# A change to a kernel

A Trainium2 kernel in raw Bass. Each change is traced through the code before it is run; then its result is given, and at the end why.

## The inputs

From the reference program:

~~~python
D_MODEL = 1024
BATCH = 1
SEQ = 256
DEPTH = 2
CHUNK = 64
N_MIXERS = 2
N_SSM_LAYERS = (DEPTH + N_MIXERS - 1) // N_MIXERS
N_ATTN_LAYERS = DEPTH // N_MIXERS
SSM_GROUP = 16
SSM_GROUPS = D_MODEL // SSM_GROUP
SSM_STATE = 64
DT_MIN = 1e-3
DT_MAX = 1e-1
DIFF_HEAD_DIM = 64
DIFF_HEADS = D_MODEL // (2 * DIFF_HEAD_DIM)
V_HEAD_DIM = 2 * DIFF_HEAD_DIM
ROPE_THETA = 10000.0
Q_BLOCK = 128
N_EXPERT_GROUPS = 4
EXPERTS_PER_GROUP = 8
TOP_K = 2
D_EXPERT = D_MODEL // 4
EPS = 1e-6
kernel_name = "hybrid_s5_diffattn_hiermoe_stream"
_drawn_inputs = setup_inputs
def setup_inputs(seed: int = 0) -> dict:
    key = jax.random.key(seed)
    ks = jax.random.split(key, 32)
    f32 = jnp.float32
    def nrm(k, shape, scale):
        return jax.random.normal(k, shape, f32) * scale
    NA, NB, L = N_SSM_LAYERS, N_ATTN_LAYERS, DEPTH
    G, P, HG = SSM_GROUPS, SSM_STATE, SSM_GROUP
    NG, NE, F = N_EXPERT_GROUPS, EXPERTS_PER_GROUP, D_EXPERT
    D = D_MODEL
    n_idx = jnp.arange(P, dtype=f32)
    return {
        'x': nrm(ks[0], (BATCH, SEQ, D), 1.0),
        'norm_mix_g': 1.0 + nrm(ks[1], (L, D), 0.02),
        'norm_ffn_g': 1.0 + nrm(ks[2], (L, D), 0.02),
        'final_norm_g': 1.0 + nrm(ks[3], (D,), 0.02),
        'ssm_w_in': nrm(ks[4], (NA, D, D), D ** -0.5),
        'ssm_lam_re': -0.5 + nrm(ks[5], (NA, G, P), 0.01),
        'ssm_lam_im': math.pi * n_idx + nrm(ks[6], (NA, G, P), 0.01),
        'ssm_log_dt': jax.random.uniform(ks[7], (NA, G), f32, math.log(DT_MIN), math.log(DT_MAX)),
        'ssm_b_re': nrm(ks[8], (NA, G, P, HG), (0.5 / HG) ** 0.5),
        'ssm_b_im': nrm(ks[9], (NA, G, P, HG), (0.5 / HG) ** 0.5),
        'ssm_c_re': nrm(ks[10], (NA, G, HG, P), (0.5 / P) ** 0.5),
        'ssm_c_im': nrm(ks[11], (NA, G, HG, P), (0.5 / P) ** 0.5),
        'ssm_d': nrm(ks[12], (NA, D), 1.0),
        'ssm_w_glu': nrm(ks[13], (NA, D, 2 * D), D ** -0.5),
        'attn_w_qkv': nrm(ks[14], (NB, D, 3 * D), D ** -0.5),
        'attn_lambda_q1': nrm(ks[15], (NB, DIFF_HEAD_DIM), 0.1),
        'attn_lambda_k1': nrm(ks[16], (NB, DIFF_HEAD_DIM), 0.1),
        'attn_lambda_q2': nrm(ks[17], (NB, DIFF_HEAD_DIM), 0.1),
        'attn_lambda_k2': nrm(ks[18], (NB, DIFF_HEAD_DIM), 0.1),
        'attn_subln_g': 1.0 + nrm(ks[19], (NB, V_HEAD_DIM), 0.02),
        'attn_w_o': nrm(ks[20], (NB, D, D), D ** -0.5),
        'moe_w_router_group': nrm(ks[21], (L, D, NG), D ** -0.5),
        'moe_b_router_group': nrm(ks[22], (L, NG), 0.01),
        'moe_w_router_expert': nrm(ks[23], (L, D, NG, NE), D ** -0.5),
        'moe_b_router_expert': nrm(ks[24], (L, NG, NE), 0.01),
        'moe_w_gate': nrm(ks[25], (L, NG, NE, D, F), D ** -0.5),
        'moe_w_up': nrm(ks[26], (L, NG, NE, D, F), D ** -0.5),
        'moe_w_down': nrm(ks[27], (L, NG, NE, F, D), F ** -0.5),
    }
def setup_inputs(seed=0):
    import zlib
    import numpy as np
    out = dict(_drawn_inputs(seed))
    spreads = {}
    factors = {'final_norm_g': 3.013, 'ssm_lam_re': 8.0, 'attn_subln_g': 3.108}
    for name, (base, spread) in spreads.items():
        noise = np.random.default_rng([zlib.crc32(name.encode()), seed]).standard_normal(out[name].shape)
        drawn = base * np.exp(spread * noise) if base else spread * noise
        out[name] = __import__('jax').numpy.asarray(drawn.astype(out[name].dtype))
    for name, factor in factors.items():
        out[name] = (out[name] * factor).astype(out[name].dtype)
    return out
~~~

## The kernel

This version passes the check below. Parts that the changes do not touch are left out, as marked.

~~~python
import math
from contextlib import ExitStack
import numpy as np
import concourse.bass as bass
from concourse import mybir
F32 = mybir.dt.float32
I32 = mybir.dt.int32
BF16 = mybir.dt.bfloat16
ALU = mybir.AluOpType
ACT = mybir.ActivationFunctionType
AX = mybir.AxisListType
P = 128
D = 1024
T = 256
TT = T // P
KD = D // P
EPS = 1e-6
SB = 4
M = T // SB
PAIRS = 32
PC = 32
OCT = 8
H = 8
DH = 64
CHUNK = 64
NG, NE, FE = 4, 8, 256
E = NG * NE
QE = 4
NQ = E // QE
SLOTS = 32
MAXPASS = T // SLOTS
UNIT = 4096
UNITS = 6
SLOTN = 8
TURNS = (0, 1, 6, 7, 2, 4, 3, 5)
ITEMS = 32
NO = -1.0e30
C_ID = 0
C_BEFORE = C_ID + P
C_ONES = C_BEFORE + P
C_SLOT = C_ONES + P
C_SKIP = C_SLOT + T + SLOTS
C_ROPE = C_SKIP + PC
C_STEP = C_ROPE + TT * 4 * 32
C_UPTO = C_STEP + NQ * 7
C_TURN = C_UPTO + 9 * 8
C_N = C_TURN + 1
def constants():
# ... lines 49 to 61 left out
    c[:, C_STEP:C_STEP + NQ * 7] = np.tile(SLOTS * np.arange(1, 8), NQ)
# ... lines 63 to 65 left out
def spread(ap, axis, n):
    a = ap.unsqueeze(axis)
    shape = list(a.shape)
    shape[axis] = n
    return a.to_broadcast(shape)
def build(nc, a, out):
    with ExitStack() as ctx:
        ctx.enter_context(nc.allow_non_contiguous_dma(reason="short runs of the small parameters"))
        def sb(name, shape, dt=F32):
            return ctx.enter_context(nc.sbuf_tensor(name, shape, dt))
        def sem(name):
            return ctx.enter_context(nc.semaphore(name))
# ... lines 78 to 88 left out
        ps = ctx.enter_context(nc.psum_tensor("ps", [P, 8, 512], F32))
        ident = con[:, C_ID:C_ID + P]
        before = con[:, C_BEFORE:C_BEFORE + P]
        ones = con[:, C_ONES:C_ONES + P]
        def part(off, n):
            return work[:, off:off + n]
        Fw = part(0, 4096).rearrange("p (r c) -> p r c", r=PAIRS)
        W2 = part(4096, 8192).rearrange("p (i r c) -> p i r c", i=2, r=PAIRS)
        X = part(12288, 64 * M).rearrange("p (o i r m) -> p o i r m", o=PAIRS // OCT, i=2, r=OCT)
# ... lines 98 to 136 left out
        o = 0
        xg = part(o, 1024).rearrange("p (k s) -> p k s", k=KD)
        o += 1024
        sel = part(o, 128).bitcast(BF16).rearrange("p (a s) -> p a s", a=TT)
        o += 128
        scw = part(o, 256).rearrange("p (a s) -> p a s", a=TT)
        o += 256
        sil = part(o, 256)
        o += 256
        hid = part(o, 256)
        o += 256
        hidT = part(o, 256)
        o += 256
        swT = part(o, 256)
        o += 256
        kept = part(o, MAXPASS * 512).rearrange("p (n c) -> p n c", n=MAXPASS)
        o += MAXPASS * 512
        lgT = sil
        lowest = part(o, 1024)
        o += 1024
        parts = [v.bitcast(BF16).rearrange("p (a k q) -> p a k q", a=TT, k=KD)
                 for v in (hT[:, 0:4, :].rearrange("p k t -> p (k t)"), hT[:, 4:8, :].rearrange("p k t -> p (k t)"), lowest)]
        yy = part(o, 1024)
        o += 1024
        lg = part(o, 72).rearrange("p (a n) -> p a n", a=TT)
# ... lines 162 to 210 left out
        y_done, g_ready = sem("y_done"), sem("g_ready")
        glu_done, sig_ready, glu_prod = sem("glu_done"), sem("sig_ready"), sem("glu_prod")
        logits_turned, logits_kept = sem("logits_turned"), sem("logits_kept")
        logits_done, gate_sub, gate_exp, mask_ready, pos_done, cum_ready = (
            sem(n) for n in ("logits_done", "gate_sub", "gate_exp", "mask_ready", "pos_done", "cum_ready"))
        sel_ready, scw_ready, gathered, xg_ready = (sem(n) for n in ("sel_ready", "scw_ready", "gathered", "xg_ready"))
        gate_done, gu_done, sil_ready, hid_ready, turned, kept_ready = (
            sem(n) for n in ("gate_done", "gu_done", "sil_ready", "hid_ready", "turned", "kept_ready"))
        down_done, y0_ready, y1_ready, scat0, scat1 = (
            sem(n) for n in ("down_done", "y0_ready", "y1_ready", "scat0", "scat1"))
        back_ready, down_ready, x_new = sem("back_ready"), sem("down_ready"), sem("x_new")
        qkv_done, qkv_kept, v_kept, qk_turned, qkT_ready = (
            sem(n) for n in ("qkv_done", "qkv_kept", "v_kept", "qk_turned", "qkT_ready"))
        lam_sum, lam_exp = sem("lam_sum"), sem("lam_exp")
        scores_done, peak_ready, exp_ready, att_ready, att_turned, attT_ready, av_done = (
            sem(n) for n in ("scores_done", "peak_ready", "exp_ready", "att_ready", "att_turned", "attT_ready", "av_done"))
        osq, ovar, oroot, o_ready, o_turned, oT_ready, wo_done = (
# ... lines 228 to 230 left out
        win = [v.rearrange("p (k n) -> p k n", k=KD) for v in places]
        pairs = [v.rearrange("p (e k f) -> p e k f", e=2, k=KD) for v in places]
        downs = [v.rearrange("p (e k n) -> p e k n", e=2, k=2) for v in places]
        def slot_of(i):
            return TURNS[i % SLOTN]
        def landing(i):
            slot = slot_of(i)
            return landed[slot], 16 * (i // SLOTN + (2 if slot < UNITS else 1))
        def unit(l, q, j):
            return 56 * l + 6 * q + j
        total_S = [ps[:, 2 * tt:2 * tt + 2, :].rearrange("p b n -> p (b n)") for tt in range(TT)]
        MOST = 2 * MAXPASS * NQ
        def passes_of(eng, l, q):
            return (eng.value_load(cum[l][0:1, q + NQ:q + NQ + 1], min_val=0, max_val=MOST),
                    eng.value_load(cum[l][0:1, q:q + 1], min_val=1, max_val=MAXPASS))
        def passes_through(eng, l, q=NQ - 1):
            return eng.value_load(cum[l][0:1, NQ + q + 1:NQ + q + 2], min_val=1, max_val=MOST)
        def first_item(eng, l):
            return 0 if l == 0 else eng.value_load(cum[0][0:1, 2 * NQ:2 * NQ + 1], min_val=1, max_val=MOST) + 1
        def stack(copy, half, n):
            quad, j = n // 4, n % 4
            ups = ps[:, 2 * half:2 * half + 2, :].rearrange("p b n -> p (b n)").rearrange("p (c m s) -> p c m s", c=KD // 2, s=SB)
            dst = U4[32 * j:32 * j + 32, :, :].rearrange("p (c a) m -> p c a m", a=4)[:, 4 * half:4 * half + 4, quad, :]
            return copy(dst, ups[32 * quad:32 * quad + 32, :, :, SB - 1 - j])
        def table_of(o):
            pr = slice(OCT * o, OCT * o + OCT)
            high = lambda i: spread(turns8[:, i, :, pr].rearrange("p n r -> p r n"), 3, 8)
            low = lambda i: spread(turns[:, i, 0:8, pr].rearrange("p n r -> p r n"), 2, 8)
            place = lambda i: table[:, i, pr, :].rearrange("p r (h l) -> p r h l", h=8)
            return high, low, place
        block = ctx.enter_context(nc.Block())
        @block.sync
        def _(sp):
            sp.dma_start(x[:], a["x"].rearrange("b (a p) d -> p (b a) d", p=P)).then_inc(s_x, 16)
            sp.dma_start(con[:], a["con"]).then_inc(s_con, 16)
            def columns(i, w, c0, kp):
                u = i if i < UNITS else slot_of(i)
                src = w.rearrange("(p k) n -> p k n" if kp else "(k p) n -> p k n", k=KD)
                sp.dma_start(win[u], src[:, :, c0:c0 + 512]).then_inc(landed[u], 16)
# ... lines 270 to 280 left out
            def whole(l, q, j):
                i = unit(l, q, j)
                here, _ = landing(i)
                name = ("moe_w_gate", "moe_w_up", "moe_w_down")[j // 2]
                w = a[name][l].rearrange("g e r c -> (g e) (r c)")
                e0 = QE * q + 2 * (j % 2)
                src = w[e0:e0 + 2, :].rearrange("e (p n) -> p e n", p=P)
                sp.dma_start(places[slot_of(i)].rearrange("p (e n) -> p e n", e=2), src).then_inc(here, 16)
# ... lines 289 to 309 left out
            def stream(l):
                for q in range(1, NQ):
                    through = passes_through(sp, l, q - 1)
                    for j in range(2 if q == 1 else 0, 6):
                        if j in (0, 1):
                            if j == 0:
                                before = passes_through(sp, l, q - 2)
                            sp.wait_ge(down_done, before * 2 + 1)
                        elif j in (2, 3):
                            sp.wait_ge(gate_done, through)
                        else:
                            sp.wait_ge(gu_done, through)
                        whole(l, q, j)
            sp.wait_ge(cum_ready, 1)
            stream(0)
            before, total = passes_through(sp, 0, NQ - 2), passes_through(sp, 0)
            for c in range(6):
                if c < 2:
                    sp.wait_ge(down_done, before * 2 + 1)
                elif c < 4:
                    sp.wait_ge(gate_done, total)
                else:
                    sp.wait_ge(gu_done, total)
                columns(unit(0, NQ, c), a["attn_w_qkv"][0], 512 * c, True)
            sp.wait_ge(down_done, total * 2 + 1)
            sp.wait_ge(s_att, 80)
            for c in range(2):
# ... lines 337 to 351 left out
            def gain(i, src):
                pool.dma_start(gains[:, i % 2, :], src.partition_broadcast(P)).then_inc(s_gain, 16)
            def pool_link(ins, n):
                ins.then_inc(pstep, 1)
                pool.wait_ge(pstep, n)
# ... lines 357 to 409 left out
            def split(l):
                for i in range(2):
                    pool.wait_ge(part_ready, 3 * l + i + 1)
                    pool.tensor_tensor(xr[:], xr[:], parts[i], ALU.subtract).then_inc(rest_ready, 1)
# ... lines 414 to 423 left out
        def _(act):
            def dma(dst, src, s):
                act.dma_start(dst, src).then_inc(s, 16)
# ... lines 427 to 430 left out
            def square(tt, src):
                act.activation(xr[:, tt, :, :].rearrange("p k q -> p (k q)"), src, ACT.Square,
                               accum_out=small[:, 8 + tt:9 + tt]).then_inc(squares, 1)
            def norm(i, added, first, both):
                if i > 0:
                    act.activation(small[:, 40:41], con[:, C_TURN:C_TURN + 1], ACT.Sqrt)
                for tt in range(TT):
                    if i in (2, 4):
                        if tt == 0:
                            act.wait_ge(scat1, first)
                        elif i == 2:
                            act.wait_ge(x_new, 1)
                        square(tt, total_S[tt])
                    else:
                        act.wait_ge(added, both if tt else first)
                        square(tt, x[:, tt, :])
                act.wait_ge(var_ready, i + 1)
                act.activation(small[:, 12:14], small[:, 10:12], ACT.Sqrt).then_inc(root_ready, 1)
                if i < 4:
                    act.wait_ge(hT_psum, i + 1)
                    for b in range(4):
                        act.copy(hT[:, 2 * b:2 * b + 2, :].rearrange("p k t -> p (k t)"),
                                 ps[:, (4 if i else 0) + b, :]).then_inc(hT_ready, 1)
            act.sem_inc(kept_ready, 1)
            norm(0, s_x, 16, 16)
            act.wait_ge(s_con, 16)
            act.wait_ge(s_lam, 64)
            act.activation(small[0:32, 2:4], small[0:32, 0:2], ACT.Exp).then_inc(dt_ready, 1)
            act.wait_ge(er_ready, 1)
            act.activation(lam[:, 4, :], lam[:, 2, :], ACT.Exp).then_inc(sin_ready, 1)
# ... lines 461 to 464 left out
            for i in range(2):
                act.copy(Cc[:, i, :, :].rearrange("p r c -> p (r c)"), ps[:, 4 + i, :]).then_inc(c_ready, 1)
            act.wait_ge(lam_psum, 8)
            for o in range(PAIRS // OCT):
                act.copy(decay[o].rearrange("p (r m) -> p r m", r=OCT)[:, :, 1:M],
                         spread(ps[:, 7, OCT * o:OCT * o + OCT], 2, M - 1)).then_inc(decay_ready, 1)
            def first(o):
                for i in range(2):
                    for g in range(2):
                        h = slice(64 * g, 64 * g + 64)
                        act.copy(W1[h, i, :, 0, 16 * g:16 * g + 16], Bb[h, i, OCT * o:OCT * o + OCT, :]).then_inc(w1_first, 1)
            def own(half):
                act.wait_ge(k_ready, half + 1)
                for j in range(SB):
                    for r in range(4):
                        kps = ps[32 * r:32 * r + 32, 6 + half, :].rearrange("p (q n) -> p q n", q=KD // 2)
                        dst = Fw[32 * j:32 * j + 32, 16 * half:16 * half + 16, :].rearrange("p (q a) n -> p q a n", a=4)
                        act.copy(dst[:, :, r, 32 * (3 - j):P], kps[:, :, 0:32 * (j + 1)]).then_inc(f_ready, 1)
            act.wait_ge(u_done, 4)
            act.wait_ge(normed, 2)
            for n in range(16):
                stack(act.copy, 0, n).then_inc(u4_ready, 1)
            act.wait_ge(bbar_ready, 1)
            act.wait_ge(cleared, 3)
            first(0)
            act.wait_ge(u_done, 8)
            for n in range(16):
                stack(act.copy, 1, n).then_inc(u4_ready, 1)
            for o in range(PAIRS // OCT):
                act.wait_ge(w1_turned, o + 1)
# ... lines 495 to 517 left out
            def moe(l):
                act.wait_ge(logits_turned, l + 1)
                act.copy(lgT[0:NG + E, :], ps[0:NG + E, 4, 0:T]).then_inc(logits_kept, 1)
                act.copy(parts[0], xr[:]).then_inc(part_ready, 1)
                act.wait_ge(gate_sub, 2 * l + 1)
                act.activation(rt[:, 8:16], rt[:, 8:16], ACT.Exp).then_inc(gate_exp, 1)
                act.wait_ge(gate_sub, 2 * l + 2)
                act.activation(rt[:, 128:144], rt[:, 128:144], ACT.Exp).then_inc(gate_exp, 1)
                for i in range(2):
                    act.wait_ge(rest_ready, 2 * l + i + 1)
                    act.copy(parts[i + 1], xr[:]).then_inc(part_ready, 1)
                act.wait_ge(cum_ready, l + 1)
                act.wait_ge(gathered, 2 * first_item(act, l) + 2)
                act.copy(xg[:, 4:8, :].rearrange("p k s -> p (k s)"), ps[:, 5, :]).then_inc(xg_ready, 1)
                for q in range(NQ):
                    n0, passes = passes_of(act, l, q)
                    with act.Fori(0, passes) as p:
                        n = n0 + p
                        act.wait_ge(gu_done, n + 1)
                        act.wait_ge(hid_ready, n + 1)
                        act.activation(sil, ps[:, 6, 0:256], ACT.Silu).then_inc(sil_ready, 1)
                        act.wait_ge(turned, n + 2)
                        act.wait_ge(scat1, n0 + 1)
                        act.copy(kept[:, bass.ds(p, 1), :].rearrange("p n c -> p (n c)"), ps[:, 7, :]).then_inc(kept_ready, 1)
                        act.wait_ge(gathered, 2 * n + 2 * l + 4)
                        act.copy(xg[:, 4:8, :].rearrange("p k s -> p (k s)"), ps[:, 5, :]).then_inc(xg_ready, 1)
                    with act.Fori(0, passes) as p:
                        n = n0 + p
                        act.wait_ge(kept_ready, n0 + passes + 1)
                        act.wait_ge(scat1, n + 1)
                        act.copy(swT, kept[:, bass.ds(p, 1), 256:512].rearrange("p n c -> p (n c)")).then_inc(back_ready, 1)
                        act.wait_ge(down_done, 2 * n + 2)
                        act.wait_ge(scat0, n + 1)
                        act.copy(yy[:, 0:512], ps[:, 7, :]).then_inc(y0_ready, 1)
                return passes_through(act, l)
            norm(1, mixed, 2, 4)
            total = moe(0)
            for n, name in enumerate(("q1", "k1", "q2", "k2")):
                dma(lam4[:, n, :], a["attn_lambda_" + name][0].partition_broadcast(P), s_att)
            dma(subg, a["attn_subln_g"][0].partition_broadcast(P), s_att)
            norm(2, scat1, total + 1, total + 1)
            act.wait_ge(lam_sum, 1)
            act.activation(asm[:, 2:4], asm[:, 0:2], ACT.Exp).then_inc(lam_exp, 1)
            def keep_v(tt):
                for c in range(4, 6):
                    act.wait_ge(qkv_done, 6 * tt + c + 1)
                    act.copy(vv[:, tt, 512 * c - 2048:512 * c - 1536], ps[:, c if tt == 0 else c % 2, :]).then_inc(v_kept, 1)
            def keep_qk(tt, c):
                act.wait_ge(qk_turned, 4 * tt + c + 1)
                act.copy(qk[:, 4 * c:4 * c + 4, tt * P:(tt + 1) * P],
                         ps[:, (6 if tt == 0 else 2) + c % 2, :].rearrange("p (h t) -> p h t", h=4)).then_inc(qkT_ready, 1)
            def soft(g):
# ... lines 570 to 581 left out
            def keep_att(g):
                act.wait_ge(att_turned, g + 1)
                if g >= 2:
                    act.wait_ge(av_done, g - 1)
                act.copy(atT[:, g % 2, :], ps[:, groups[g][4], :]).then_inc(attT_ready, 1)
            def keep_o(n):
                act.wait_ge(av_done, (1, 2, 4, 6)[n])
                act.copy(osb[n // 2][:, 512 * (n % 2):512 * (n % 2) + 512], ps[:, (7, 7, 6, 7)[n], :]).then_inc(osq, 1)
            def root_o(b):
                act.wait_ge(ovar, b + 1)
                act.activation(asm[:, 32 + 8 * b:40 + 8 * b], asm[:, 16 + 8 * b:24 + 8 * b], ACT.Sqrt).then_inc(oroot, 1)
            def keep_oT(b, c, bank):
                act.wait_ge(o_turned, 2 * b + c + 1)
                act.copy(oT[:, 4 * c:4 * c + 4, b * P:(b + 1) * P],
                         ps[:, bank, :].rearrange("p (h t) -> p h t", h=4)).then_inc(oT_ready, 1)
# ... lines 597 to 629 left out
        def _(dve):
            count = [0]
            def link(ins):
                count[0] += 1
                ins.then_inc(dstep, 1)
                dve.wait_ge(dstep, count[0])
            TTo, TS, STT, RED = dve.tensor_tensor, dve.tensor_scalar, dve.scalar_tensor_tensor, dve.tensor_reduce
            def norm(i):
                dve.wait_ge(squares, 2 * i + 2)
                TS(small[:, 10:12], small[:, 8:10], 1.0 / D, EPS, ALU.mult, ALU.add).then_inc(var_ready, 1)
                dve.wait_ge(root_ready, i + 1)
                link(dve.reciprocal(small[:, 14:16], small[:, 12:14]))
                if i == 0:
                    dve.wait_ge(s_gain0, 16)
                else:
                    dve.wait_ge(s_gain, 16 * i)
                for tt in range(TT):
                    if i < 4:
                        STT(xr[:, tt, :, :], x[:, tt, :].rearrange("p (q k) -> p k q", k=KD), small[:, 14 + tt:15 + tt],
                            gains[:, i % 2, :].rearrange("p (q k) -> p k q", k=KD), ALU.mult, ALU.mult).then_inc(normed, 1)
                    else:
                        STT(xr[:, tt, :, :].rearrange("p k q -> p (k q)"), total_S[tt], small[:, 14 + tt:15 + tt],
                            gains[:, i % 2, :], ALU.mult, ALU.mult).then_inc(final_ready, 1)
            dve.sem_inc(hid_ready, 1)
            norm(0)
            L = lambda n: lam[:, n, :]
            V = lambda n: lam2[:, n, :]
# ... lines 657 to 661 left out
            MAGIC = 1.5 * 2.0 ** 23
# ... lines 663 to 670 left out
            PI_IN = 3.1415925
# ... lines 672 to 695 left out
            TP = ps[:, 6, 0:192].rearrange("p (n r) -> p n r", n=6)
# ... lines 697 to 709 left out
            def cmul(dst, n, v, w):
                s = [t1[:, 128 * k:128 * k + 32 * n].rearrange("p (n r) -> p n r", n=n) for k in range(4)]
                TTo(s[0], v(0), w(0), ALU.mult)
                TTo(s[1], v(1), w(1), ALU.mult)
                TTo(s[2], v(0), w(1), ALU.mult)
                link(TTo(s[3], v(1), w(0), ALU.mult))
                TTo(dst(0), s[0], s[1], ALU.subtract)
                link(TTo(dst(1), s[2], s[3], ALU.add))
            def powers(table, lo, n, by, base):
                cmul(lambda i: table[:, i, lo:lo + n, :], n,
                     lambda i: table[:, i, base:base + n, :], lambda i: spread(table[:, i, by, :], 1, n))
            def to_one(table, n):
                s = [t[:, 0:32 * n].rearrange("p (n r) -> p n r", n=n) for t in (t1, t2)]
                v = [table[:, i, 1:n + 1, :] for i in range(2)]
                TTo(s[0], v[0], v[0], ALU.mult)
                link(TTo(s[1], v[1], v[1], ALU.mult))
                link(TTo(s[0], s[0], s[1], ALU.add))
                link(TS(s[0], s[0], -0.5, 1.5, ALU.mult, ALU.add))
                TTo(v[0], v[0], s[0], ALU.mult)
                link(TTo(v[1], v[1], s[0], ALU.mult))
# ... lines 730 to 780 left out
            def tabulate(o):
                high, low, place = table_of(o)
                for i, op in enumerate((ALU.subtract, ALU.add)):
                    TTo(v8(t1), high(0), low(i), ALU.mult)
                    link(TTo(v8(t2), high(1), low(1 - i), ALU.mult))
                    link(TTo(place(i), v8(t1), v8(t2), op))
                dve.sem_inc(table_ready, 1)
            def states(o):
# ... lines 789 to 820 left out
                dve.sem_inc(last_state, 1)
            def skips(half):
                dve.wait_ge(k_done, 2 * half + 2)
                taps = ps[:, 6 + half, :].rearrange("p (q n) -> p q n", q=KD // 2)[:, :, 0:PC]
                TTo(taps, taps, skip[:, 4 * half:4 * half + 4, :], ALU.add).then_inc(k_ready, 1)
            tabulate(0)
            for o in range(3):
# ... lines 828 to 839 left out
            def first_best(dst, v, n, best, tmp, least):
                link(RED(best, v, AX.X, ALU.max))
                link(TTo(tmp, v, spread(best, 2, n), ALU.is_equal))
                link(STT(tmp, tmp, -16.0, spread(con[:, C_SLOT:C_SLOT + n], 1, TT), ALU.mult, ALU.add))
                link(RED(least, tmp, AX.X, ALU.min))
                link(TTo(dst, tmp, spread(least, 2, n), ALU.is_equal))
            def moe(l):
# ... lines 847 to 908 left out
                sel4 = lambda v: v.rearrange("p a (e s) -> p a e s", e=QE)
                def select(strip, slots):
                    for tt in range(TT):
                        TTo(sel4(sel)[:, tt], spread(slot1[:, tt, strip], 2, SLOTS),
                            spread(con[:, slots], 1, QE), ALU.is_equal).then_inc(sel_ready, 1)
                def weigh(strip, builds):
                    dve.wait_ge(sel_ready, 2 * builds + 2)
                    for tt in range(TT):
                        TTo(sel4(scw)[:, tt], sel4(sel)[:, tt],
                            spread(comb[:, tt, strip], 2, SLOTS), ALU.mult).then_inc(scw_ready, 1)
                def strip_of(i):
                    return bass.ds(dve.value_load(items[0:1, bass.ds(i, 1)], min_val=0, max_val=E - QE), QE)
                def slots_of(i):
                    return bass.ds(dve.value_load(items[0:1, bass.ds(i + ITEMS, 1)], min_val=0, max_val=T) + C_SLOT, SLOTS)
                base = 0 if l == 0 else dve.value_load(cum[0][0:1, 2 * NQ:2 * NQ + 1], min_val=1, max_val=MOST)
# ... lines 924 to 927 left out
                IT = rt[:, 256:256 + ITEMS * 8].rearrange("p (i q) -> p i q", i=ITEMS)
# ... lines 929 to 937 left out
                link(TS(items[:, ITEMS:2 * ITEMS], rt[:, 128:160], float(SLOTS), float(T), ALU.mult, ALU.min))
                dve.wait_ge(gathered, 2 * (base + l) + 2)
                dve.tensor_copy(xg[:, 0:4, :].rearrange("p k s -> p (k s)"), ps[:, 4, :]).then_inc(xg_ready, 1)
                strip1, slots1 = strip_of(1), slots_of(1)
                dve.wait_ge(scw_ready, 2 * (base + l) + 2)
                select(strip1, slots1)
                for q in range(NQ):
                    n0, passes = passes_of(dve, l, q)
                    i0 = dve.value_load(items[0:1, 2 * ITEMS + q:2 * ITEMS + q + 1], min_val=0, max_val=ITEMS - MAXPASS - 2)
                    with dve.Fori(0, passes) as p:
                        n = n0 + p
                        i = i0 + p
                        dve.wait_ge(sil_ready, n + 1)
                        dve.wait_ge(turned, n + 1)
                        TTo(hid.rearrange("s (k p) -> s p k", k=2), ps[:, 6, 256:512].rearrange("s (p k) -> s p k", k=2),
                            sil.rearrange("s (p k) -> s p k", k=2), ALU.mult).then_inc(hid_ready, 1)
                        dve.wait_ge(gathered, 2 * n + 2 * l + 4)
                        dve.tensor_copy(xg[:, 0:4, :].rearrange("p k s -> p (k s)"), ps[:, 4, :]).then_inc(xg_ready, 1)
                        strip1, strip2, slots2 = strip_of(i + 1), strip_of(i + 2), slots_of(i + 2)
                        dve.wait_ge(turned, n + 2)
                        weigh(strip1, n + 2 * l + 1)
                        dve.wait_ge(scw_ready, 2 * n + 2 * l + 4)
                        select(strip2, slots2)
                    with dve.Fori(0, passes) as p:
                        n = n0 + p
                        dve.wait_ge(kept_ready, n0 + passes + 1)
                        dve.wait_ge(down_done, 2 * n + 1)
                        dve.tensor_copy(hidT, kept[:, bass.ds(p, 1), 0:256].rearrange("p n c -> p (n c)")).then_inc(down_ready, 1)
                        dve.wait_ge(down_done, 2 * n + 3)
                        dve.wait_ge(scat1, n + 1)
                        dve.tensor_copy(yy[:, 512:1024], ps[:, 6, :]).then_inc(y1_ready, 1)
                if l == 0:
                    total = passes_through(dve, 0)
                    dve.wait_ge(scat1, total + 1)
                    dve.tensor_copy(x[:, 1, :], total_S[1]).then_inc(x_new, 1)
                    dve.wait_ge(squares, 5)
                    dve.tensor_copy(x[:, 0, :], total_S[0]).then_inc(x_new, 1)
                    dve.wait_ge(x_new, 2)
            norm(1)
            moe(0)
# ... lines 978 to 1003 left out
            def peak(g):
                b, _, heads, sbank, _, _, _ = groups[g]
                keys = P * (b + 1)
                row = soft_row[:, g % 2, :]
                dve.wait_ge(scores_done, g + 1)
                sv = ps[:, sbank:sbank + 2, :].rearrange("p j (h n) -> p j h n", h=heads)
                for j in range(2):
                    ins = dve.memset(sv[0:CHUNK, j, :, keys - CHUNK:keys], NO)
                link(ins)
                link(RED(row[:, 0:2 * heads].rearrange("p (j h) -> p j h", j=2), sv, AX.X, ALU.max))
                TS(row[:, 8:8 + 2 * heads], row[:, 0:2 * heads], -(DH ** -0.5), None, ALU.mult).then_inc(peak_ready, 1)
# ... lines 1015 to 1031 left out
            def norm_o(b):
                hv = osb[b].rearrange("p (h e) -> p h e", h=H)
                sqv = osq2.rearrange("p (h e) -> p h e", h=H)
                dve.wait_ge(osq, 2 * b + 2)
                dve.wait_ge(qkv_kept, 8)
                link(TTo(sqv, hv, hv, ALU.mult))
                link(RED(asm[:, 16 + 8 * b:24 + 8 * b], sqv, AX.X, ALU.add))
                TS(asm[:, 16 + 8 * b:24 + 8 * b], asm[:, 16 + 8 * b:24 + 8 * b], 1.0 / P, EPS, ALU.mult, ALU.add).then_inc(ovar, 1)
                dve.wait_ge(oroot, b + 1)
                link(dve.reciprocal(asm[:, 32 + 8 * b:40 + 8 * b], asm[:, 32 + 8 * b:40 + 8 * b]))
                link(TTo(hv, hv, spread(asm[:, 32 + 8 * b:40 + 8 * b], 2, P), ALU.mult))
                TTo(hv, hv, spread(subg, 1, H), ALU.mult).then_inc(o_ready, 1)
            def add_mix(n, bank):
                b, c = n // 2, n % 2
                dve.wait_ge(wo_done, n + 1)
                TTo(x[:, b, 512 * c:512 * c + 512], x[:, b, 512 * c:512 * c + 512], ps[:, bank, :], ALU.add).then_inc(mixed, 1)
# ... lines 1048 to 1075 left out
        def _(pe):
            mm = pe.matmul
            def turn(i):
                for tt in range(TT):
                    pe.wait_ge(normed, 2 * i + 1 + tt)
                    for k in range(KD):
                        ins = pe.transpose(ps[:, (4 if i else 0) + k // 2, 256 * (k % 2) + P * tt:256 * (k % 2) + P * tt + P],
                                           xr[:, tt, k, :], ident)
                ins.then_inc(hT_psum, 1)
# ... lines 1085 to 1113 left out
            def taps(o):
                pe.wait_ge(w2_ready, o + 1)
                for r in range(OCT):
                    pair = OCT * o + r
                    q = slice(32 * (pair % 4), 32 * (pair % 4) + 32)
                    at0 = P * (pair // 4 % 4)
                    for lo, hi, tap in ((0, PC, Cb), (PC, P, W2)):
                        for i in range(2):
                            ins = mm(ps[q, 6 + pair // 16, at0 + lo:at0 + hi], W1[:, i, r, 0, :], tap[:, i, pair, 0:hi - lo],
                                     start=(i == 0), stop=(i == 1))
                ins.then_inc(k_done, 1)
# ... lines 1125 to 1150 left out
            def y(pair):
                return ps[:, pair // 8, 64 * (pair % 8):64 * (pair % 8) + 64]
# ... lines 1153 to 1178 left out
            def moe(l):
# ... lines 1180 to 1193 left out
                mm(ps[:, 5, 192:224], ones, msk[:, 0, :], start=True, stop=False)
                mm(ps[:, 5, 192:224], ones, msk[:, 1, :], start=False, stop=True).then_inc(pos_done, 1)
                def gather(ks):
                    for k in ks:
                        for tt in range(TT):
                            for i in range(3):
                                ins = mm(ps[:, 4 + k // 4, P * (k % 4):P * (k % 4) + P], parts[i][:, tt, k, :], sel[:, tt, :],
                                         start=(tt == 0 and i == 0), stop=(tt == TT - 1 and i == 2))
                        if k % 4 == 3:
                            ins.then_inc(gathered, 1)
                def wait_landed(q, j):
                    for e in range(2):
                        here, count = landing(unit(l, q, j + e))
                        pe.wait_ge(here, count)
                    return [slot_of(unit(l, q, j + e)) for e in range(2)]
                def project_pair(q, j, done):
                    slots = wait_landed(q, j)
                    for k in range(KD):
                        for e in range(QE):
                            s = slice(32 * e, 32 * e + 32)
                            ins = mm(ps[s, 6, 128 * j:128 * j + 256], xg[:, k, s], pairs[slots[e // 2]][:, e % 2, k, :],
                                     start=(k == 0), stop=(k == KD - 1))
                    ins.then_inc(done, 1)
                def turn_hid(n):
                    pe.wait_ge(kept_ready, n + 1)
                    pe.wait_ge(scw_ready, 2 * n + 2 * l + 2)
                    for tt in range(TT):
                        pe.transpose(ps[:, 7, 256 + P * tt:256 + P * tt + P], scw[:, tt, :], ident)
                    pe.wait_ge(hid_ready, n + 2)
                    for k in range(2):
                        ins = pe.transpose(ps[:, 7, P * k:P * k + P], hid[:, P * k:P * k + P], ident)
                    ins.then_inc(turned, 1)
                pe.wait_ge(cum_ready, l + 1)
                pe.wait_ge(part_ready, 3 * l + 3)
                pe.wait_ge(sel_ready, 2 * (first_item(pe, l) + l) + 2)
                gather(range(KD))
                for q in range(NQ):
                    n0, passes = passes_of(pe, l, q)
                    with pe.Fori(0, passes) as p:
                        n = n0 + p
                        pe.wait_ge(xg_ready, 2 * n + 2 * l + 2)
                        project_pair(q, 0, gate_done)
                        project_pair(q, 2, gu_done)
                        if q < NQ - 1:
                            pe.wait_ge(sel_ready, 2 * n + 4 * l + 4)
                            gather(range(4))
                            turn_hid(n)
                            gather(range(4, KD))
                        else:
                            turn_hid(n)
                            pe.wait_ge(sel_ready, 2 * n + 4 * l + 4)
                            gather(range(KD))
                    slots = wait_landed(q, 4)
                    with pe.Fori(0, passes) as p:
                        n = n0 + p
                        pe.wait_ge(kept_ready, n0 + passes + 1)
                        pe.wait_ge(down_ready, n + 1)
                        for half in range(2):
                            for k in range(2):
                                for e in range(QE):
                                    s = slice(32 * e, 32 * e + 32)
                                    ins = mm(ps[s, 7 - half, :], hidT[:, P * k + 32 * e:P * k + 32 * e + 32],
                                             downs[slots[e // 2]][:, e % 2, k, 512 * half:512 * half + 512],
                                             start=(k == 0), stop=(k == 1))
                            ins.then_inc(down_done, 1)
                        for half, (y_here, scat) in enumerate(((y0_ready, scat0), (y1_ready, scat1))):
                            pe.wait_ge(y_here, n + 1)
                            pe.wait_ge(back_ready, n + 1)
                            for tt in range(TT):
                                ins = mm(ps[:, 2 * tt + half, :], swT[:, P * tt:P * tt + P],
                                         yy[:, 512 * half:512 * half + 512], start=False, stop=True, skip_group_check=True)
                            ins.then_inc(scat, 1)
            def residual(l):
                for tt in range(TT):
                    pe.wait_ge(mixed, 4 * l + 2 * tt + 2)
                    if l == 1:
                        pe.wait_ge(mixed, 8)
                    for half in range(2):
                        mm(ps[:, 2 * tt + half, :], ident, x[:, tt, 512 * half:512 * half + 512], start=True, stop=True)
            residual(0)
            turn(1)
            moe(0)
            turn(2)
            def project(tt, c):
                slot = slot_of(unit(0, NQ, c))
                pe.wait_ge(*landing(unit(0, NQ, c)))
                if tt:
                    if c in (0, 1):
# ... lines 1282 to 1290 left out
            def turn_qk(tt, c):
                i = 4 * tt + c
                pe.wait_ge(qkv_kept, i + 1)
                if i in (2, 3, 6, 7):
                    pe.wait_ge(qkT_ready, i - 1)
                for h in range(4):
                    ins = pe.transpose(ps[:, (6 if tt == 0 else 2) + c % 2, P * h:P * h + P], nat[:, c % 2, P * h:P * h + P], ident)
                ins.then_inc(qk_turned, 1)
            def scores(g):
                b, h0, heads, sbank, _, _, _ = groups[g]
                keys = P * (b + 1)
                pe.wait_ge(qkT_ready, 4 * (b + 1))
                if g in (1, 4, 5):
                    pe.wait_ge(exp_ready, exps[0 if g == 1 else g - 2])
                for h in range(heads):
                    for j in range(2):
                        s = slice(64 * j, 64 * j + 64)
                        ins = mm(ps[:, sbank + j, keys * h:keys * h + keys], qk[s, h0 + h, b * P:(b + 1) * P],
                                 qk[s, 8 + h0 + h, 0:keys], start=True, stop=True)
                ins.then_inc(scores_done, 1)
            def turn_att(g):
                pe.wait_ge(att_ready, g + 1)
                if g:
                    pe.wait_ge(attT_ready, g)
                for n in range(4):
                    ins = pe.transpose(ps[:, groups[g][4], P * n:P * n + P], at[:, P * n:P * n + P], ident)
                ins.then_inc(att_turned, 1)
# ... lines 1318 to 1331 left out
            def turn_o(b, c, bank):
                pe.wait_ge(o_ready, b + 1)
                if b == 0 and c == 1:
                    pe.wait_ge(oT_ready, 1)
                for h in range(4):
                    ins = pe.transpose(ps[:, bank, P * h:P * h + P], osb[b][:, 512 * c + P * h:512 * c + P * h + P], ident)
                ins.then_inc(o_turned, 1)
            def out_proj(n, bank):
                b, c = n // 2, n % 2
                slot = slot_of(unit(0, NQ, 6 + c))
                pe.wait_ge(*landing(unit(0, NQ, 6 + c)))
                pe.wait_ge(oT_ready, 2 * b + 2)
                if n:
                    pe.wait_ge(mixed, 4 + min(n, 2))
                for k in range(KD):
                    ins = mm(ps[:, bank, :], oT[:, k, b * P:(b + 1) * P], win[slot][:, k, :],
                             start=(k == 0), stop=(k == KD - 1))
                ins.then_inc(wo_done, 1)
# ... lines 1350 to 1401 left out
_INS = ['x', 'norm_mix_g', 'norm_ffn_g', 'final_norm_g', 'ssm_w_in', 'ssm_lam_re', 'ssm_lam_im', 'ssm_log_dt',
# ... lines 1403 to 1405 left out
def kernel(**inputs):
    import concourse.bacc as bacc
    from concourse.bass_utils import run_bass_kernel_spmd as run
    nc = bacc.Bacc("TRN2", target_bir_lowering=False, num_devices=1)
    arrays = {"in_con": constants()}
    for name in _INS:
        arrays["in_" + name] = np.ascontiguousarray(inputs[name])
    aps = {n[3:]: nc.dram_tensor(n, v.shape, mybir.dt.from_np(v.dtype), kind="ExternalInput").ap() for n, v in arrays.items()}
    out = nc.dram_tensor("out", (1, T, D), F32, kind="ExternalOutput").ap()
    build(nc, aps, out)
    return run(nc, [arrays], core_ids=[0]).results[0]["out"]
~~~

## The check

Each version is built for the chip and then run in the instruction-level simulator with its race detector on. The run must end, and the outputs must be finite and agree with the reference within bounds. A version can fail by a data race, a semaphore race, a deadlock, NaN or inf, wrong values, a read of memory that it has not written, or a refusal by the build. The simulator fills memory that was never written with NaN and refuses most reads of bytes that still belong to an earlier tile. The race detector takes semaphore waits and drains, with what follows from them, as order. Queue order serves between TensorE's matmuls and transposes, except in the row-tile case below; on another engine it does not order a compute instruction's write after an earlier compute instruction's read, whatever the distance. It also counts as data races, when nothing orders them, two engines on one PSUM bank and 32-partition quadrant, reads included; two matmuls from different row tiles of one tiling mode into one bank and quadrant; and two Pool instructions in which different Q7 cores both read or both write the same 16 partitions, the cores being counted from each operand's start partition. A wait on an engine's compute instruction covers its earlier compute instructions. Most reads of SBUF or PSUM bytes last written under another tensor's name are refused, padding included.

## Change 1, to the kernel above

~~~diff
--- before.py
+++ after.py
@@ -149,8 +149,6 @@
         o += 256
         swT = part(o, 256)
         o += 256
-        kept = part(o, MAXPASS * 512).rearrange("p (n c) -> p n c", n=MAXPASS)
-        o += MAXPASS * 512
         lgT = sil
         lowest = part(o, 1024)
         o += 1024
@@ -214,8 +212,8 @@
         logits_done, gate_sub, gate_exp, mask_ready, pos_done, cum_ready = (
             sem(n) for n in ("logits_done", "gate_sub", "gate_exp", "mask_ready", "pos_done", "cum_ready"))
         sel_ready, scw_ready, gathered, xg_ready = (sem(n) for n in ("sel_ready", "scw_ready", "gathered", "xg_ready"))
-        gate_done, gu_done, sil_ready, hid_ready, turned, kept_ready = (
-            sem(n) for n in ("gate_done", "gu_done", "sil_ready", "hid_ready", "turned", "kept_ready"))
+        gate_done, gu_done, sil_ready, hid_ready, turned = (
+            sem(n) for n in ("gate_done", "gu_done", "sil_ready", "hid_ready", "turned"))
         down_done, y0_ready, y1_ready, scat0, scat1 = (
             sem(n) for n in ("down_done", "y0_ready", "y1_ready", "scat0", "scat1"))
         back_ready, down_ready, x_new = sem("back_ready"), sem("down_ready"), sem("x_new")
@@ -451,7 +449,6 @@
                     for b in range(4):
                         act.copy(hT[:, 2 * b:2 * b + 2, :].rearrange("p k t -> p (k t)"),
                                  ps[:, (4 if i else 0) + b, :]).then_inc(hT_ready, 1)
-            act.sem_inc(kept_ready, 1)
             norm(0, s_x, 16, 16)
             act.wait_ge(s_con, 16)
             act.wait_ge(s_lam, 64)
@@ -533,22 +530,16 @@
                     n0, passes = passes_of(act, l, q)
                     with act.Fori(0, passes) as p:
                         n = n0 + p
-                        act.wait_ge(gu_done, n + 1)
+                        act.wait_ge(gate_done, n + 1)
                         act.wait_ge(hid_ready, n + 1)
                         act.activation(sil, ps[:, 6, 0:256], ACT.Silu).then_inc(sil_ready, 1)
                         act.wait_ge(turned, n + 2)
-                        act.wait_ge(scat1, n0 + 1)
-                        act.copy(kept[:, bass.ds(p, 1), :].rearrange("p n c -> p (n c)"), ps[:, 7, :]).then_inc(kept_ready, 1)
+                        act.wait_ge(scat1, n + 1)
+                        act.copy(swT, ps[:, 7, 256:512]).then_inc(back_ready, 1)
                         act.wait_ge(gathered, 2 * n + 2 * l + 4)
                         act.copy(xg[:, 4:8, :].rearrange("p k s -> p (k s)"), ps[:, 5, :]).then_inc(xg_ready, 1)
-                    with act.Fori(0, passes) as p:
-                        n = n0 + p
-                        act.wait_ge(kept_ready, n0 + passes + 1)
-                        act.wait_ge(scat1, n + 1)
-                        act.copy(swT, kept[:, bass.ds(p, 1), 256:512].rearrange("p n c -> p (n c)")).then_inc(back_ready, 1)
-                        act.wait_ge(down_done, 2 * n + 2)
-                        act.wait_ge(scat0, n + 1)
-                        act.copy(yy[:, 0:512], ps[:, 7, :]).then_inc(y0_ready, 1)
+                        act.wait_ge(down_done, 2 * n + 3)
+                        act.copy(yy[:, 512:1024], ps[:, 7, :]).then_inc(y1_ready, 1)
                 return passes_through(act, l)
             norm(1, mixed, 2, 4)
             total = moe(0)
@@ -948,24 +939,23 @@
                         n = n0 + p
                         i = i0 + p
                         dve.wait_ge(sil_ready, n + 1)
+                        dve.wait_ge(gu_done, n + 1)
                         dve.wait_ge(turned, n + 1)
-                        TTo(hid.rearrange("s (k p) -> s p k", k=2), ps[:, 6, 256:512].rearrange("s (p k) -> s p k", k=2),
+                        TTo(hid.rearrange("s (k p) -> s p k", k=2), ps[:, 7, 0:256].rearrange("s (p k) -> s p k", k=2),
                             sil.rearrange("s (p k) -> s p k", k=2), ALU.mult).then_inc(hid_ready, 1)
+                        dve.wait_ge(gathered, 2 * n + 2 * l + 3)
+                        dve.tensor_copy(xg[:, 0:4, :].rearrange("p k s -> p (k s)"), ps[:, 4, :]).then_inc(xg_ready, 1)
+                        dve.wait_ge(turned, n + 2)
+                        dve.wait_ge(down_done, 2 * n + 1)
+                        dve.tensor_copy(hidT, ps[:, 7, 0:256]).then_inc(down_ready, 1)
+                        strip1, strip2, slots2 = strip_of(i + 1), strip_of(i + 2), slots_of(i + 2)
+                        dve.wait_ge(down_done, 2 * n + 2)
+                        dve.wait_ge(scat0, n + 1)
+                        dve.tensor_copy(yy[:, 0:512], ps[:, 6, :]).then_inc(y0_ready, 1)
+                        weigh(strip1, n + 2 * l + 1)
                         dve.wait_ge(gathered, 2 * n + 2 * l + 4)
-                        dve.tensor_copy(xg[:, 0:4, :].rearrange("p k s -> p (k s)"), ps[:, 4, :]).then_inc(xg_ready, 1)
-                        strip1, strip2, slots2 = strip_of(i + 1), strip_of(i + 2), slots_of(i + 2)
-                        dve.wait_ge(turned, n + 2)
-                        weigh(strip1, n + 2 * l + 1)
                         dve.wait_ge(scw_ready, 2 * n + 2 * l + 4)
                         select(strip2, slots2)
-                    with dve.Fori(0, passes) as p:
-                        n = n0 + p
-                        dve.wait_ge(kept_ready, n0 + passes + 1)
-                        dve.wait_ge(down_done, 2 * n + 1)
-                        dve.tensor_copy(hidT, kept[:, bass.ds(p, 1), 0:256].rearrange("p n c -> p (n c)")).then_inc(down_ready, 1)
-                        dve.wait_ge(down_done, 2 * n + 3)
-                        dve.wait_ge(scat1, n + 1)
-                        dve.tensor_copy(yy[:, 512:1024], ps[:, 6, :]).then_inc(y1_ready, 1)
                 if l == 0:
                     total = passes_through(dve, 0)
                     dve.wait_ge(scat1, total + 1)
@@ -1211,15 +1201,14 @@
                     for k in range(KD):
                         for e in range(QE):
                             s = slice(32 * e, 32 * e + 32)
-                            ins = mm(ps[s, 6, 128 * j:128 * j + 256], xg[:, k, s], pairs[slots[e // 2]][:, e % 2, k, :],
+                            ins = mm(ps[s, 6 + j // 2, 0:256], xg[:, k, s], pairs[slots[e // 2]][:, e % 2, k, :],
                                      start=(k == 0), stop=(k == KD - 1))
                     ins.then_inc(done, 1)
                 def turn_hid(n):
-                    pe.wait_ge(kept_ready, n + 1)
                     pe.wait_ge(scw_ready, 2 * n + 2 * l + 2)
+                    pe.wait_ge(hid_ready, n + 2)
                     for tt in range(TT):
                         pe.transpose(ps[:, 7, 256 + P * tt:256 + P * tt + P], scw[:, tt, :], ident)
-                    pe.wait_ge(hid_ready, n + 2)
                     for k in range(2):
                         ins = pe.transpose(ps[:, 7, P * k:P * k + P], hid[:, P * k:P * k + P], ident)
                     ins.then_inc(turned, 1)
@@ -1234,31 +1223,24 @@
                         pe.wait_ge(xg_ready, 2 * n + 2 * l + 2)
                         project_pair(q, 0, gate_done)
                         project_pair(q, 2, gu_done)
-                        if q < NQ - 1:
-                            pe.wait_ge(sel_ready, 2 * n + 4 * l + 4)
-                            gather(range(4))
-                            turn_hid(n)
-                            gather(range(4, KD))
-                        else:
-                            turn_hid(n)
-                            pe.wait_ge(sel_ready, 2 * n + 4 * l + 4)
-                            gather(range(KD))
-                    slots = wait_landed(q, 4)
-                    with pe.Fori(0, passes) as p:
-                        n = n0 + p
-                        pe.wait_ge(kept_ready, n0 + passes + 1)
+                        pe.wait_ge(sel_ready, 2 * n + 4 * l + 4)
+                        gather(range(4))
+                        turn_hid(n)
+                        gather(range(4, KD))
+                        slots = wait_landed(q, 4)
                         pe.wait_ge(down_ready, n + 1)
                         for half in range(2):
+                            if half:
+                                pe.wait_ge(back_ready, n + 1)
                             for k in range(2):
                                 for e in range(QE):
                                     s = slice(32 * e, 32 * e + 32)
-                                    ins = mm(ps[s, 7 - half, :], hidT[:, P * k + 32 * e:P * k + 32 * e + 32],
+                                    ins = mm(ps[s, 6 + half, :], hidT[:, P * k + 32 * e:P * k + 32 * e + 32],
                                              downs[slots[e // 2]][:, e % 2, k, 512 * half:512 * half + 512],
                                              start=(k == 0), stop=(k == 1))
                             ins.then_inc(down_done, 1)
                         for half, (y_here, scat) in enumerate(((y0_ready, scat0), (y1_ready, scat1))):
                             pe.wait_ge(y_here, n + 1)
-                            pe.wait_ge(back_ready, n + 1)
                             for tt in range(TT):
                                 ins = mm(ps[:, 2 * tt + half, :], swT[:, P * tt:P * tt + P],
                                          yy[:, 512 * half:512 * half + 512], start=False, stop=True, skip_group_check=True)
~~~

### Trace

1. The hunks, in order.
- `kept` is removed from `work`, so `lowest`, `yy`, `lg` and whatever follows move down by `MAXPASS * 512` = 8 * 512 = 4096 columns.
- Semaphore `kept_ready` is removed, with its `act.sem_inc(kept_ready, 1)`.
- ACT: Silu waits `gate_done`, not `gu_done`. `swT` is copied directly from bank 7, columns 256:512. The second loop is gone, and ACT now fills `yy[:, 512:1024]` from bank 7.
- DVE: the product reads bank 7, columns 0:256, after `gu_done`. The `xg` copy from bank 4 waits for the first gather half. `hidT` is copied directly from bank 7, columns 0:256. `yy[:, 0:512]` comes from bank 6. The second loop is gone.
- PE: gate goes to bank 6 and up to bank 7, each in columns 0:256. `turn_hid` waits for `hid_ready` first and no longer for `kept_ready`. Both loops merge. The down halves go to banks 6 and 7, the second after `back_ready`.

2. Space and names. `work` needs less, so no sum is needed. `kept` and `kept_ready` have no remaining printed use: the diff removes their waits in `turn_hid`, in both ACT loops, in the DVE loop and in the PE loop. Views move inside one tensor, `work`, so no name changes. Whether the moved views meet an older live view depends partly on omitted lines and stays open.

3. Starting counts. `hid_ready` starts at 1 by `dve.sem_inc(hid_ready, 1)`. The waits `turned >= n + 1`, `down_done >= 2n + 1`, `scat0 >= n + 1` and `scat1 >= n + 1` on trip n imply starting values of 1. The unchanged `norm(2, scat1, total + 1, total + 1)` and `down_done, total * 2 + 1` fit that. The increments themselves are in the omitted lines.

4. Gate and up, trip 0 of layer 0. PE waits `xg_ready >= 2`, fills bank 6 and increments `gate_done` to 1, then fills bank 7 and increments `gu_done` to 1. Does Silu collide with the up projection? Silu reads bank 6 while PE writes bank 7, so the banks differ. DVE waits `sil_ready >= 1` and `gu_done >= 1`, then reads bank 7 and `sil` (one PSUM input, one SBUF input) and raises `hid_ready` to 2. PE's next write to bank 7 is in `turn_hid`, after `hid_ready >= 2`. Closed. Moving the scw transposes behind that wait matters, since they write bank 7 as well, and the wait precedes them.

5. Gathers. PE waits `sel_ready >= 4` and gathers into bank 4, and `gathered` goes from 2 to 3. DVE waits `gathered >= 3` and copies bank 4 into the first half of `xg`. Both projections precede that gather on PE, so their reads of `xg` are covered. PE moves on to bank 7 and then bank 5, and ACT reads bank 5 after `gathered >= 4`. On trip 1 PE waits `xg_ready >= 4`, which needs both copies of trip 0. Closed.

6. The direct reads of bank 7 after `turn_hid(0)`. PE writes columns 256:512 (scw) and 0:256 (hid), all 128 partitions, and raises `turned` to 2. Two engines then read that bank:
- ACT: `act.wait_ge(turned, n + 2)`, `act.wait_ge(scat1, n + 1)`, then `act.copy(swT, ps[:, 7, 256:512])`.
- DVE: `dve.wait_ge(turned, n + 2)`, `dve.wait_ge(down_done, 2 * n + 1)`, then `dve.tensor_copy(hidT, ps[:, 7, 0:256])`.

Is either ordered after the other? On trip 0, ACT needs `turned >= 2` and `scat1 >= 1`; DVE needs `turned >= 2` and `down_done >= 1`. The last two are starting values.

7. Looking for an indirect edge. The ACT copy signals `back_ready`, which only PE waits on, before down half 1. DVE's copy signals `down_ready`, which only PE waits on, before down half 0. DVE's earlier waits (`sil_ready`, `gu_done`, `gathered >= 3`) lie before ACT's copy: `sil_ready` comes from Silu, an earlier ACT instruction. ACT's earlier waits (`gate_done`, `hid_ready >= 1`) do not reach the `hidT` copy of the same trip. PE's first wait on either signal comes after both reads may have begun. No path joins the two reads.

8. Does it matter that both are reads at disjoint columns? The Trainium skill's page on PSUM says that ScalarE and VectorE reads in one bank and quadrant collide, also at disjoint columns of the bank, and that ordering must go by bank and quadrant. The check also counts reads. Both operands cover all four quadrants of bank 7, so the pair is unordered on one bank.

9. A middle trip, n = 3. ACT waits `turned >= 5` and `scat1 >= 4`; DVE waits `turned >= 5` and `down_done >= 7`. PE finishes trip 2's down and scatter before it starts trip 3's projections, so the second wait on each side is already met. `turned` again releases both. The last trip of each quad has the same lines, and so does layer 1. The former code had only ACT read bank 7 there, into `kept`, with DVE taking its half from SBUF after `kept_ready`.

10. The rest of a trip. Down half 0 writes bank 6 after `down_ready >= 1`, which follows Silu's read through `sil_ready` and `hid_ready`. Half 1 writes bank 7 after `back_ready >= 1` and the earlier `down_ready`, so both reads of step 6 are over. DVE reads bank 6 after `down_done >= 2`, while PE writes bank 7. ACT reads bank 7 after `down_done >= 3`. The scatters wait for `y0_ready` and `y1_ready`, so the next gate and up writes of banks 6 and 7 come after the readers. Closed.

11. Deadlock. The down stage needs units j = 4, 5 of its quad, released by the previous quad's `gu_done`. Gate units of quad q wait for downs of q - 2. In fused order those increments come from earlier quads, so no cycle appears. DVE signals `down_ready` and `y0_ready` before waiting `gathered >= 4`, and PE has issued that gather before the down stage. Closed.

12. `swT` reuse: the write follows `scat1 >= n + 1`, the previous trip's last scatter. `hidT` reuse follows `down_done >= 2n + 1`. `yy[:, 0:512]` follows `scat0 >= n + 1`, and the upper half follows the `scat1` wait earlier on ACT. `scw` is rewritten after `turned >= n + 2`. All closed.

13. Weighing. Values, counts and progress look coherent, and the moved offsets stay partly open. The fault of steps 6 to 9 lies on every trip, whatever the input: ACT and DVE read bank 7 in all quadrants, released by the same `turned` value, with nothing between them. The forecast is a data race reported in the first pass of the first MoE layer.

Verdict before the run: it fails with a data race (chance of passing: 5 in 100).

### Result

The version failed with a data race.

~~~text
PsumBankConflict: PSUM bank conflict (core 0): DVE READ(ps) and the earlier Activation READ(ps) both use PSUM bank 7, partitions 0-31, and nothing orders them: the earlier instruction is Activation instruction #202 and engine DVE is only synchronized with Activation instructions through #201.
Prior Instruction I-1022 : ACT TensorCopy wait:S[scat1]>=R[Activation_tmp_1013] out=[dt.float32@work_set+2176:[[18560, 128], [1, 256]]] in=[dt.float32@ps_set+3840:[[4096, 128], [1, 256]]]  update:S[back_ready]++1
Current Instruction I-2538 : DVE TensorCopy wait:S[down_done]>=R[DVE_tmp_2535] out=[dt.float32@work_set+1920:[[18560, 128], [1, 256]]] in=[dt.float32@ps_set+3584:[[4096, 128], [1, 256]]]  update:S[down_ready]++1
~~~

## Trying a fix

Step 6 found this fault: instruction I-1022 is the `swT` copy from columns 256:512 (#202), I-2538 the `hidT` copy from columns 0:256, both on bank 7. DVE is synchronized only through #201. A wait on `back_ready` supplies the missing order.

~~~diff
--- before.py
+++ after.py
@@ -948,4 +948,5 @@
                         dve.wait_ge(turned, n + 2)
                         dve.wait_ge(down_done, 2 * n + 1)
+                        dve.wait_ge(back_ready, n + 1)
                         dve.tensor_copy(hidT, ps[:, 7, 0:256]).then_inc(down_ready, 1)
                         strip1, strip2, slots2 = strip_of(i + 1), strip_of(i + 2), slots_of(i + 2)
~~~

ACT raises `back_ready` to n + 1 with its bank 7 read, so DVE's read comes after it on every trip. That ACT copy needs only `turned` and the previous trip's `scat1`, so no cycle forms, and the next `back_ready` increment follows `down_ready`. The count is the one PE already uses. The remaining risk is a fault the first one hid, mainly the views moved down by 4096 columns against left-out lines. Chance of passing: 84 in 100.

The patched version passed the check.

The run reports no race, and its values agree within the bounds; the patched version was not run on a chip. The wait cures the fault. It puts the two bank 7 copies in order, and with them down half 0, which waits for `down_ready` and so now comes after ACT's copy too. The forecast's remark on the moved views was a guess at left-out lines.

## Why change 1 failed

The deciding rule, in the message and in the Trainium skill's PSUM page, goes by bank and quadrant: reads against reads count, and disjoint columns do not help.

The original kernel let ACT alone read the bank into `kept`; DVE took its half from SBUF after `kept_ready`.

A chip would be harmed whenever the two reads overlap: the PSUM page measures such reads raising `PSUM_COLLISION` and mostly returning wrong data.

The trace in hindsight. Step 6 found the pair and steps 7 and 8 decided it: no path joins the two copies, and disjoint columns of one bank still count. Step 9's values for n = 3 recount: `turned` 5, `scat1` 4, `down_done` 7.

Step 3 inferred starting counts of 1 from waits, the increments being left out. Step 2 is wrong in a detail: the first ACT loop had no wait on `kept_ready`, only the increment on its copy into `kept`. It left the moved views open: the patched version keeps the change's offsets, and its run passed with them. The failing run had gone through step 4 and the first gather of step 5 before the reported DVE copy. It settles neither the output values nor the rest of steps 5, 10, 11 and 12; the patched version, which adds one wait, supports them. The message does not print the layer or trip that step 13 forecast.

To carry over. When a change replaces one engine's copy of a whole PSUM bank by two engines' copies of its parts, and both touch one 32-partition quadrant, check for a semaphore path between those two reads. A common release is no order, and disjoint columns do not separate them.
